# A change to a kernel

A Trainium2 kernel in Tile. Each change is traced through the code before it is run; then its result is given, and at the end why.

## The inputs

From the reference program:

~~~python
D_MODEL = 1024
BATCH = 1
SEQ = 512
DEPTH = 1
HEAD_DIM = 64
N_Q_HEADS = 8
N_KV_HEADS = 2
Q_GROUP = N_Q_HEADS // N_KV_HEADS
ATTN_WIDTH = N_Q_HEADS * HEAD_DIM
KV_WIDTH = N_KV_HEADS * HEAD_DIM
WINDOW = 128
ATTN_BLOCK = 128
ROPE_DIM = HEAD_DIM // 4
ROPE_THETA = 500000.0
N_G_HEADS = 8
G_HEAD_DIM = 64
GMLP_WIDTH = N_G_HEADS * G_HEAD_DIM
CHUNK = 128
MIX_WIDTH = ATTN_WIDTH + GMLP_WIDTH
IN_WIDTH = ATTN_WIDTH + 2 * KV_WIDTH + 2 * GMLP_WIDTH
SPLITS = (ATTN_WIDTH, ATTN_WIDTH + KV_WIDTH, ATTN_WIDTH + 2 * KV_WIDTH,
          ATTN_WIDTH + 2 * KV_WIDTH + GMLP_WIDTH)
N_EXPERTS = 32
TOP_K = 4
D_EXPERT = D_MODEL
SWIGLU_LIMIT = 7.0
SWIGLU_ALPHA = 1.702
EXPERT_BLOCK = 256
LN_EPS = 1e-5
DEEPNORM_ALPHA = (2.0 * DEPTH) ** 0.25
DEEPNORM_BETA = (8.0 * DEPTH) ** -0.25
kernel_name = "hybrid_swa_sink_gmlp_moe_deepnorm"
_first_inputs = setup_inputs
_narrow_inputs = setup_inputs
~~~

The reference program's inputs, by name, type and shape:

~~~text
x: float32 [1, 512, 1024]
positions: int32 [1, 512]
ln_in_g: float32 [1024]
ln_in_b: float32 [1024]
w_in: float32 [1, 1024, 1792]
b_in: float32 [1, 1792]
sinks: float32 [1, 8]
gn_g: float32 [1, 64]
gn_b: float32 [1, 64]
w_s: float32 [1, 8, 128, 128]
b_s: float32 [1, 8, 128]
w_out: float32 [1, 1024, 1024]
b_out: float32 [1, 1024]
ln1_g: float32 [1, 1024]
ln1_b: float32 [1, 1024]
w_router: float32 [1, 1024, 32]
b_router: float32 [1, 32]
w_gate_up: float32 [1, 32, 1024, 2048]
b_gate_up: float32 [1, 32, 2048]
w_down: float32 [1, 32, 1024, 1024]
b_down: float32 [1, 32, 1024]
ln2_g: float32 [1, 1024]
ln2_b: float32 [1, 1024]
~~~

## The kernel

This version passes the check below. Parts that the changes do not touch are left out, as marked.

~~~python
import math
from contextlib import ExitStack, contextmanager
import numpy as np
import concourse.bass as bass
import concourse.tile as tile
from concourse import mybir
from concourse._compat import with_exitstack
from concourse.masks import make_identity
F32 = mybir.dt.float32
F32R = mybir.dt.float32r
BF = mybir.dt.bfloat16
I32 = mybir.dt.int32
U32 = mybir.dt.uint32
U8 = mybir.dt.uint8
AF = mybir.ActivationFunctionType
OP = mybir.AluOpType
AX = mybir.AxisListType
PSUM = bass.MemoryType.PSUM
P = 128
D = 1024
S = 512
T = S // P
KT = D // P
HD = 64
NQ = 8
NKV = 2
E = 32
TOPK = 4
EPS = 1e-5
ALPHA = 2.0 ** 0.25
MAGIC = 12582912.0
NEG = -1e30
NRING_A = 3
NRING_B = 4
NSPLIT = 6
FM = 23
NPOOL = 6
LOOK = 4
INV_FREQ = [float(v) for v in np.float32(500000.0) ** (-np.arange(0, 16, 2, dtype=np.float32) / np.float32(16))]
def _bits(v, n):
    m, e = math.frexp(v)
    return math.ldexp(round(math.ldexp(m, n)), e - n)
# ... lines 43 to 52 left out
PIF = 3.1415925
PLAN = "L SS SS X SS SS X SS SS " + "L " * 13 + "SS SS"
@with_exitstack
def kernel_body(ctx: ExitStack, tc: tile.TileContext, x, pos, gb_in, w_in, b_in, sinks,
# ... lines 57 to 59 left out
    def rows(ap, n):
        return bass.AP(tensor=ap.tensor, offset=ap.offset, ap=[[0, P], [1, n]])
    const = ctx.enter_context(tc.tile_pool(name="const", bufs=1))
    ring = ctx.enter_context(tc.tile_pool(name="ring", bufs=NRING_A, reuse_waits="tile"))
    split = ctx.enter_context(tc.tile_pool(name="split", bufs=NSPLIT))
    dram = ctx.enter_context(tc.tile_pool(name="dram", bufs=1, space=bass.MemoryType.DRAM))
    h1d = dram.tile([S, D], F32, name="h1d")
    keep = ctx.enter_context(tc.tile_pool(name="keep", bufs=1))
    late = ExitStack()
    psp = ExitStack()
    ps = [psp.enter_context(tc.tile_pool(name="psp", bufs=1, space=PSUM))]
    def ps_pair(tag):
        return ps[0].tile([P, 2, 512], F32, name=tag)
    def ps_one():
        return ps[0].tile([P, 512], F32, name="accA", bufs=T)
    def ps_acc():
        return ps[0].tile([P, 2, 512], F32, name="acc", bufs=3)
    def ps_m():
        return ps[0].tile([P, 512], F32, name="misc", bufs=2)
    rings = [(ring, NRING_A)]
    turn = [0]
    def ring_tile(shape):
        if len(rings) == 1:
            return ring.tile(shape, F32, name="raw")
        i = turn[0]
        turn[0] = (i + 1) % (NRING_A + NRING_B)
        return rings[0 if i < NRING_A else 1][0].tile(shape, F32, name="raw")
    def load_w(src):
        raw = ring_tile([P, 4, 512])
        nc.sync.dma_start(out=raw, in_=src)
        return raw
    @contextmanager
    def in_order():
        traced = nc.cur_bb.bb.instructions
        n = len(traced)
        yield
        last = {}
        for i in traced[n:]:
            if i.engine in last:
                tc.add_manual_dep(i, last[i.engine].name, mybir.DependencyInfo(
                    mybir.DependencyClass.NoSync, mybir.DependencyReason.DATA), reason="in_order")
            last[i.engine] = i
    lo_turn = [0, 1 << 30, 3]
    def split_half(src, eng=None):
        hi = split.tile([P, 2, 512], F32R, name="hi")
        lo = split.tile([P, 2, 512], F32R, name="lo")
        nc.scalar.copy(out=hi, in_=src)
        lo_turn[0] += 1
        late_ = lo_turn[0] - lo_turn[1]
        eng = eng or nc.gpsimd if eng or 0 <= lo_turn[0] - FM < NPOOL or (lo_turn[0] % 5 in (1, 3) if late_ < 0 else late_ == lo_turn[2]) else nc.vector
        eng.tensor_sub(lo, src, hi)
        return hi, lo
    class Stream:
        def __init__(self):
            self.raw, self.parts, self.taken, self.done = [], {}, 0, 0
        def add(self, raw):
            self.raw.append(raw)
        def take(self, look=LOOK, eng=None):
            q = self.taken
            self.taken += 1
            while self.done <= q + look and self.done < 2 * len(self.raw):
                raw = self.raw[self.done // 2]
                self.parts[self.done] = split_half(raw[:, 2 * (self.done % 2):2 * (self.done % 2) + 2], eng)
                self.done += 1
            return self.parts.pop(q)
    stream = Stream()
    def neg_rsqrt(pool, dst, src, shape, scale, tag):
        w = pool.tile([P, 3] + shape, F32, name=tag, bufs=2)
        a, y, z = w[:, 0], w[:, 1], w[:, 2]
        vec = nc.vector
        vec.tensor_scalar(a, src, scale, EPS, op0=OP.mult, op1=OP.add)
# ... lines 131 to 140 left out
    def finish(pool, mv, n):
        rb = pool.tile([P, 2, n], F32, name="rb%d" % n, bufs=2)
        neg_rsqrt(pool, rb[:, 0], mv[:, :, 1], [n], 1.0, "nr%d" % n)
        nc.vector.tensor_mul(rb[:, 1], mv[:, :, 0], rb[:, 0])
        nc.vector.tensor_scalar(rb[:, 0], rb[:, 0], -1.0, None, op0=OP.mult)
        return rb[:, 0], rb[:, 1]
    ident = const.tile([P, P], F32)
    make_identity(nc, ident)
    hn = keep.tile([P, T, D], F32, name="hn")
    with ExitStack() as pc:
        def rpool(stack, name, bufs):
            return stack.enter_context(tc.tile_pool(name=name, bufs=bufs, side="right", reuse_waits="tile"))
# ... lines 153 to 160 left out
        gbt = pst.tile([16, P], F32, name="gbt")
        post = pst.tile([P, T], I32, name="post")
# ... lines 163 to 170 left out
        ones = pst.tile([P, P], F32, name="ones")
        nc.gpsimd.memset(ones, 1.0)
        mlow = pin.tile([P, P], F32, name="mlow")
        nc.gpsimd.affine_select(out=mlow, in_=ones, pattern=[[1, P]], compare_op=OP.is_ge, fill=0.0,
                                base=0, channel_multiplier=-1)
        mup = pin.tile([P, P], F32, name="mup")
        nc.gpsimd.affine_select(out=mup, in_=ones, pattern=[[-1, P]], compare_op=OP.is_gt, fill=0.0,
                                base=0, channel_multiplier=1)
        msel = pin.tile([P, P], U8, name="msel")
        tril = pin.tile([P, P], F32, name="tril")
# ... lines 181 to 183 left out
        inv = pst.tile([P, 8], F32, name="inv")
        for i in range(8):
            nc.gpsimd.memset(inv[:, i:i + 1], INV_FREQ[i])
        raw_kv = ring.tile([P, 4, 512], F32, name="raw")
# ... lines 188 to 190 left out
        bin_t = pin.tile([P, 768], F32, name="bin")
        nc.sync.dma_start(out=bin_t, in_=rows(b_in, 768))
        bg_raw = pst.tile([33, D], F32, name="bgr")
# ... lines 194 to 197 left out
        sink_t = pin.tile([P, NQ], F32, name="sink")
        bst = pin.tile([P, NQ], F32, name="bst")
        gng = pin.tile([P, HD], F32, name="gng")
        gnb = pin.tile([P, HD], F32, name="gnb")
        wst = pin.tile([P, NQ, P], F32, name="wst")
        for dst, src in ((sink_t, rows(sinks, NQ)), (bst, b_sT), (gng, rows(gn_g, HD)), (gnb, rows(gn_b, HD)), (wst, w_sT)):
# ... lines 204 to 206 left out
        bo = pin.tile([P, D], F32, name="bo")
# ... lines 208 to 215 left out
        for raw in raws:
# ... lines 217 to 219 left out
        gb = pst.tile([P, 2, KT], F32, name="gb")
        nc.vector.tensor_copy(gb.rearrange("p a k -> p (a k)"), gbp[:, 0:16])
        tT = pw.tile([P, 2, KT, S], F32R, name="tT")
        def split_T(src_p, k):
            nc.scalar.copy(out=tT[:, 0, k], in_=src_p)
            nc.vector.tensor_sub(tT[:, 1, k], src_p, tT[:, 0, k])
        def three(o, t, k, hi, lo, first, last):
            a = tT[:, 0, k, t * P:(t + 1) * P]
            b = tT[:, 1, k, t * P:(t + 1) * P]
            nc.tensor.matmul(o, lhsT=a, rhs=hi, start=first, stop=False)
            nc.tensor.matmul(o, lhsT=a, rhs=lo, start=False, stop=False)
            nc.tensor.matmul(o, lhsT=b, rhs=hi, start=False, stop=last)
        st = {}
        def bn(t, j):
            if t not in st:
                st[t] = wk.tile([P, 2, 6], F32, name="st%d" % t, bufs=1)
            nc.vector.bn_stats(st[t][:, j], hn[:, t, j * 512:(j + 1) * 512])
        def norm_in(ts):
            mv = wk.tile([P, len(ts), 2], F32, name="mv%d" % len(ts))
            for j, t in enumerate(ts):
                nc.vector.bn_aggr(mv[:, j], st[t])
            r, b = finish(wk, mv, len(ts))
            for j, t in enumerate(ts):
                nc.vector.tensor_scalar(hn[:, t], hn[:, t], r[:, j:j + 1], b[:, j:j + 1], op0=OP.mult, op1=OP.add)
        def turn_in(ts, q, eng):
# ... lines 245 to 248 left out
            hf = pst.tile([P, kn, n * P], F32, name="hf%d" % n, bufs=2)
# ... lines 250 to 266 left out
        def query(t, q):
            hi, lo = wq[q]
            for j in range(2):
                k = 2 * q + j
                three(accq[t], t, k, hi[:, j], lo[:, j], k == 0, k == KT - 1)
        def keyval(t, q):
            hi, lo = (w.rearrange("p a b -> p (a b)").rearrange("p (k n) -> p k n", n=256) for w in wkv[q])
            for j in range(4):
                k = 4 * q + j
                three(akv[:, t], t, k, hi[:, j], lo[:, j], k == 0, k == KT - 1)
        def rotary():
            posf = pst.tile([P, T], F32, name="posf")
            nc.gpsimd.tensor_copy(posf, post)
            ang = pst.tile([P, T, 8], F32, name="ang")
# ... lines 281 to 283 left out
            NA = T * 8
            trm = pst.tile([P, 3, NA], F32, name="trm")
            mq = pst.tile([P, 4, NA], F32, name="mq")
            v = nc.gpsimd
            pr = pst.tile([P, 3, NA], F32, name="pr")
            def mul_add(a, n, c):
                p = pr if len(a.shape) == 3 else pr[:, 0]
                v.tensor_scalar(p, n, c, None, op0=OP.mult)
                v.tensor_add(a, a, p)
            def rnd(dst, src, scale):
                v.tensor_scalar(dst, src, scale, MAGIC, op0=OP.mult, op1=OP.add)
                v.tensor_scalar(dst, dst, -MAGIC, None, op0=OP.add)
# ... lines 296 to 302 left out
            nred = pst.tile([P, 3, NA], F32, name="nred")
            def reduce(a, n):
                rnd(n, a, 1.0 / PI2)
                for cc in (C1, C2, C3):
                    mul_add(a, n, -cc)
# ... lines 308 to 318 left out
        with in_order():
# ... lines 320 to 330 left out
            query(0, 0)
            wq.append(stream.take(0, nc.gpsimd))
            wq.append(stream.take(0, nc.gpsimd))
            query(0, 1)
            lo = turn_in([1], 0, "v")
# ... lines 336 to 342 left out
            query(1, 0)
            wkv.append(stream.take(0, nc.vector))
            wkv.append(stream.take(0, nc.vector))
            angles = rotary()
            bn(3, 0)
# ... lines 348 to 355 left out
            sc = pin.tile([P, 2, T, 8], F32, name="sc")
# ... lines 357 to 362 left out
            bg = pin.tile([33, D], F32R, name="bg")
            nc.scalar.copy(out=bg, in_=bg_raw)
            nc.vector.tensor_sub(bg[32:33], bg_raw[32:33], bg[32:33])
            oner = pin.tile([33, P], F32R, name="oner")
            nc.scalar.copy(out=oner, in_=ones[0:33])
        p0.close()
        pa = pi.enter_context(ExitStack())
        att = rpool(pa, "att", 1)
        qk = pin.tile([P, T, 640], F32, name="qk")
        vt = pin.tile([P, T, 128], F32, name="vt")
        gu = pin.tile([P, T, 512], F32, name="gu")
        gv = pin.tile([P, T, 512], F32, name="gv")
        gvh = gv.rearrange("p t (h d) -> p t h d", d=HD)
        kT = att.tile([P, NKV, 2, S], F32R, name="kT")
        def rope(t0, c0, nh):
            ap = qk[:, t0:t0 + 2, c0:c0 + nh * HD].rearrange("p t (h d) -> p t h d", d=HD)
            sh = [P, 2, nh, 8]
            sb, cb = (sc[:, j, t0:t0 + 2, None, :].to_broadcast(sh) for j in range(2))
            r = pin.tile([P, 4] + sh[1:], F32, name="rp%d" % nh)
            a, b = ap[:, :, :, 0:8], ap[:, :, :, 8:16]
            nc.vector.tensor_mul(r[:, 0], a, cb)
            nc.vector.tensor_mul(r[:, 1], b, sb)
            nc.vector.tensor_mul(r[:, 2], b, cb)
            nc.vector.tensor_mul(r[:, 3], a, sb)
            nc.vector.tensor_sub(a, r[:, 0], r[:, 1])
            nc.vector.tensor_add(b, r[:, 2], r[:, 3])
        def bias_q(t):
            nc.vector.tensor_add(qk[:, t, 0:512], accq[t], bin_t[:, 0:512])
        def bias_kv(t):
            nc.vector.tensor_add(qk[:, t, 512:640], akv[:, t, 0:128], bin_t[:, 512:640])
            nc.vector.tensor_add(vt[:, t], akv[:, t, 128:256], bin_t[:, 640:768])
        def gating():
            for c, dst in ((512, gv), (0, gu)):
                acc = [ps_one() for _ in range(T)]
                for q in range(4):
                    hi, lo = stream.take()
                    for j in range(2):
                        k = q * 2 + j
                        for t in range(T):
                            if k == 0:
                                nc.tensor.matmul(acc[t], lhsT=oner, rhs=bg[:, c:c + 512], start=True, stop=False)
                            three(acc[t], t, k, hi[:, j], lo[:, j], False, k == KT - 1)
                            if k == KT - 1:
                                nc.scalar.activation(dst[:, t], acc[t], AF.Gelu)
                            yield
        fill = gating()
        def run(n):
            for _ in range(n):
                next(fill, None)
        H, hT_ = {}, {}
        def heads(n):
            kh = att.tile([P, NKV, 2, 2, HD], F32R, name="kh")
            kv = qk[:, n, 512:640].rearrange("p (g d) -> p g d", d=HD)
            for j in range(2):
                nc.scalar.copy(out=kh[:, :, 0, j], in_=kv)
                nc.vector.tensor_sub(kh[:, :, 1, j], kv, kh[:, :, 0, j])
            qh = att.tile([P, NQ, 2, HD], F32R, name="qh")
            qv = qk[:, n, 0:512].rearrange("p (h d) -> p h d", d=HD)
            nc.scalar.activation(qh[:, :, 0], qv, AF.Copy, scale=0.125)
            nc.vector.scalar_tensor_tensor(qh[:, :, 1], qv, 0.125, qh[:, :, 0], op0=OP.mult, op1=OP.subtract)
            H[n] = kh, qh
        def turn_k(n):
            khf = H[n][0].bitcast(F32)
            pt = ps_m()
            for g in range(NKV):
                for a in range(2):
                    i = g * 2 + a
                    nc.tensor.transpose(pt[:, i * P:(i + 1) * P], khf[:, g, a].rearrange("p a d -> p (a d)"), ident)
            nc.scalar.copy(out=kT[:, :, :, n * P:(n + 1) * P], in_=pt.rearrange("p (g a q) -> p g a q", g=2, a=2))
        def turn_q(n, g):
            qhf = H[n][1].bitcast(F32)
            pt = ps_m()
            for j in range(4):
                nc.tensor.transpose(pt[:, j * P:(j + 1) * P], qhf[:, g * 4 + j].rearrange("p a d -> p (a d)"), ident)
            qT = att.tile([P, 4, P], F32R, name="qT", bufs=2)
            nc.scalar.copy(out=qT, in_=pt.rearrange("p (h q) -> p h q", h=4))
            hT_[n, g] = qT
        A = {}
        def scores(n, g):
            sp = ps_pair("accD").rearrange("p a b -> p (a b)").rearrange("p (h j) -> p h j", j=256)
            k0, c0 = ((n - 1) * P, 0) if n else (0, P)
            for j in range(4):
                for a in range(2):
                    nc.tensor.matmul(sp[:, j, c0:256], lhsT=hT_[n, g][:, j], rhs=kT[:, g, a, k0:(n + 1) * P],
                                     start=a == 0, stop=a == 1)
            sb = att.tile([P, 4, P], F32, name="sb", bufs=2)
            if n:
                nc.scalar.copy(out=sb, in_=sp[:, :, 0:P])
            else:
                nc.gpsimd.memset(sb, NEG)
            A[n, g] = sp, sb
        def largest(n, g):
            sp, sb = A[n, g]
            nc.vector.copy_predicated(sb, msel[:, None, :].to_broadcast([P, 4, P]), sp[:, :, P:256])
            sm = att.tile([P, 5, 4], F32, name="sm", bufs=2)
            sk = sink_t[:, g * 4:g * 4 + 4]
            nc.vector.reduce_max(sm[:, 0], sb, axis=AX.X)
            nc.vector.tensor_tensor(sm[:, 0], sm[:, 0], sk, op=OP.max)
            nc.vector.tensor_scalar(sm[:, 1], sm[:, 0], -1.0, None, op0=OP.mult)
            nc.vector.tensor_add(sm[:, 2], sk, sm[:, 1])
            A[n, g] = sb, sm
        def exps(n, g):
            sb, sm = A[n, g]
            nc.scalar.activation(sm[:, 2], sm[:, 2], AF.Exp)
            for j in range(4):
                nc.scalar.activation(sb[:, j], sb[:, j], AF.Exp, bias=sm[:, 1, j:j + 1], scale=1.0,
                                     accum_out=sm[:, 3, j:j + 1])
        def turn_p(n, g):
            sb, sm = A[n, g]
            pt = ps_m()
            for j in range(4):
                nc.tensor.transpose(pt[:, j * P:(j + 1) * P], sb[:, j], ident)
            ptv = pt.rearrange("p (h q) -> p h q", h=4)
            pcur = att.tile([P, 4, P], F32, name="pcur", bufs=2)
            nc.vector.tensor_mul(pcur, ptv, mlow[:, None, :].to_broadcast([P, 4, P]))
            pprv = None
            if n:
                pprv = att.tile([P, 4, P], F32, name="pprv", bufs=2)
                nc.vector.tensor_mul(pprv, ptv, mup[:, None, :].to_broadcast([P, 4, P]))
            nc.vector.tensor_add(sm[:, 3], sm[:, 3], sm[:, 2])
            nc.vector.reciprocal(sm[:, 4], sm[:, 3])
            A[n, g] = pcur, pprv, sm
        def values(n, g):
            pcur, pprv, sm = A[n, g]
            po = ps_m()
            for j in range(4):
                if n:
                    nc.tensor.matmul(po[:, j * HD:(j + 1) * HD], lhsT=pprv[:, j],
                                     rhs=vt[:, n - 1, g * HD:(g + 1) * HD], start=True, stop=False)
                nc.tensor.matmul(po[:, j * HD:(j + 1) * HD], lhsT=pcur[:, j],
                                 rhs=vt[:, n, g * HD:(g + 1) * HD], start=not n, stop=True)
            A[n, g] = po, sm
        def weighted(n, g):
            po, sm = A.pop((n, g))
            nc.vector.tensor_tensor(qk[:, n, g * 256:(g + 1) * 256].rearrange("p (h d) -> p h d", d=HD),
                                    po[:, 0:256].rearrange("p (h d) -> p h d", d=HD),
                                    sm[:, 4, :, None].to_broadcast([P, 4, HD]), op=OP.mult)
        def gate_norm(t):
            gt = gvh[:, t:t + 2]
            gm = pin.tile([P, 2, 2, NQ], F32, name="gm")
            sq = pin.tile([P, 2, NQ, HD], F32, name="sq")
            nc.vector.reduce_sum(gm[:, 0], gt, axis=AX.X)
            nc.vector.tensor_scalar(gm[:, 0], gm[:, 0], 1.0 / HD, None, op0=OP.mult)
            nc.vector.tensor_tensor(gt, gt, gm[:, 0, :, :, None].to_broadcast([P, 2, NQ, HD]), op=OP.subtract)
            nc.scalar.activation(sq, gt, AF.Square)
            yield
            nc.vector.reduce_sum(gm[:, 1], sq, axis=AX.X)
            neg_rsqrt(pin, gm[:, 0], gm[:, 1], [2, NQ], 1.0 / HD, "nr8")
            nc.vector.scalar_tensor_tensor(gt, gt, -1.0, gm[:, 0, :, :, None].to_broadcast([P, 2, NQ, HD]),
                                           op0=OP.mult, op1=OP.mult)
            for j in range(2):
                nc.gpsimd.tensor_mul(gt[:, j], gt[:, j], gng[:, None, :].to_broadcast([P, NQ, HD]))
                nc.gpsimd.tensor_add(gt[:, j], gt[:, j], gnb[:, None, :].to_broadcast([P, NQ, HD]))
            yield
        def residual_in():
            nc.vector.tensor_scalar(gbb, gbb, ALPHA, None, op0=OP.mult)
            nc.gpsimd.tensor_add(gbb[:, 1], gbb[:, 1], bo)
            yield
            for t in range(T):
                nc.gpsimd.tensor_mul(hn[:, t], hn[:, t], gbb[:, 0])
                nc.gpsimd.tensor_add(hn[:, t], hn[:, t], gbb[:, 1])
                yield
        res = residual_in()
        gn = [gate_norm(0), gate_norm(2)]
        def slot(i):
            a, b = ((divmod(j, 2)) if 0 <= j < 2 * T else None for j in (i, i - 1))
            if b:
                turn_p(*b)
            if a:
                scores(*a)
            run(3)
            if a:
                largest(*a)
            if b:
                values(*b)
            if a:
                exps(*a)
            if b:
                weighted(*b)
            n = i // 2 + 1
            if n < T:
                if i % 2:
                    turn_k(n)
                    turn_q(n, 0)
                else:
                    heads(n)
            if a and not i % 2:
                turn_q(a[0], 1)
            run(5)
        with in_order():
            for t in (0, 1):
                bias_q(t)
# ... lines 555 to 571 left out
            for t in (2, 3):
                bias_kv(t)
            rope(2, 512, NKV)
            run(4)
            tri = nc.gpsimd.affine_select(out=wst, in_=wst, pattern=[[0, NQ], [1, P]], compare_op=OP.is_ge,
                                          fill=0.0, base=0, channel_multiplier=-1)
            for i in range(2 * T + 1):
                slot(i)
                if i >= 2:
                    next(res, None)
                if i >= 5:
                    next(gn[(i - 5) // 2], None)
            run(64)
            for g in range(2):
                pm = ps_pair("accD").rearrange("p a b -> p (a b)")
                for h in range(4 * g, 4 * g + 4):
                    pmv = pm[:, h % 4 * 256:h % 4 * 256 + 256].rearrange("p (t d) -> p t d", d=HD)
                    nc.tensor.matmul(pmv, lhsT=wst[:, h], rhs=gvh[:, :, h], start=True, stop=True)
                    gs = gu[:, :, h * HD:(h + 1) * HD]
                    nc.vector.scalar_tensor_tensor(gs, pmv, bst[:, h:h + 1], gs, op0=OP.add, op1=OP.mult)
            for _ in res:
                pass
        pa.close()
        for k in range(KT):
            pt = ps_m()
            for t in range(T):
                src = qk[:, t, k * P:(k + 1) * P] if k < 4 else gu[:, t, (k - 4) * P:(k - 3) * P]
                nc.tensor.transpose(pt[:, t * P:(t + 1) * P], src, ident)
            split_T(pt, k)
        pi.close()
        rt = ctx.enter_context(tc.tile_pool(name="rt", bufs=1, reuse_waits="tile"))
        ring_b = late.enter_context(tc.tile_pool(name="ringb", bufs=NRING_B, reuse_waits="tile"))
        rings.append((ring_b, NRING_B))
        wk2 = rpool(pc, "wk2", 2)
        l1 = [wk2.tile([P, D], F32, name="bc") for _ in range(2)]
# ... lines 607 to 609 left out
        wr = wk2.tile([P, KT, E], F32, name="wr", bufs=1)
        nc.sync.dma_start(out=wr, in_=w_router.rearrange("o (k p) e -> p (o k) e", p=P))
        brt = wk2.tile([P, E], F32, name="brt", bufs=1)
        nc.sync.dma_start(out=brt, in_=rows(b_router, E))
        wrh = wk2.tile([P, KT, 2, E], F32R, name="wrh", bufs=1)
        nc.scalar.copy(out=wrh[:, :, 0], in_=wr)
        nc.gpsimd.tensor_sub(wrh[:, :, 1], wr, wrh[:, :, 0])
        E2 = 2 * E
        def iota(tile_ap, n, base=0, cm=0):
            nc.gpsimd.iota(tile_ap, pattern=[[1, n]], base=base, channel_multiplier=cm,
                           allow_small_or_imprecise_dtypes=True)
        prow = rt.tile([P, 1], F32, name="prow")
        iota(prow, 1, cm=1)
        ie = rt.tile([P, E], F32, name="ie")
        iota(ie, E)
        slot1 = rt.tile([P, 2 * P], F32, name="slot1")
        nc.gpsimd.memset(slot1[:, 192:256], -1.0)
        iota(slot1[:, 0:192], 192, base=1)
        itok = rt.tile([P, S], F32, name="itok")
        iota(itok, S)
        oneb = rt.tile([P, P], BF, name="oneb")
        nc.gpsimd.memset(oneb, 1.0)
        before = rt.tile([P, P], BF, name="before")
        nc.gpsimd.affine_select(out=before, in_=oneb, pattern=[[1, P]], compare_op=OP.is_gt, fill=0.0,
                                base=0, channel_multiplier=-1)
        mhalf = rt.tile([P, 2, P], F32, name="mhalf")
        nc.gpsimd.memset(mhalf, 1.0)
        nc.gpsimd.memset(mhalf[:, 1, 64:P], 0.0)
        base = rt.tile([P, E], F32, name="base")
        nc.vector.tensor_scalar(base, ie, -1.0, float(E - 1), op0=OP.mult, op1=OP.add)
        nc.vector.memset(base[:, 0:1], 1.0e6)
        tmpc = rt.tile([P, 4], F32, name="tmpc")
# ... lines 642 to 648 left out
        zro = rt.tile([P, E], F32, name="zro")
        nc.gpsimd.memset(zro, 0.0)
        aux = rt.tile([P, T, E, 4], F32R, name="aux")
        aux0 = rt.tile([P, T, 4], F32R, name="aux0")
# ... lines 653 to 657 left out
        bt = rt.tile([P, D], F32R, name="bt")
        braw = wk2.tile([P, D], F32, name="braw", bufs=1)
        for j in range(4):
            nc.sync.dma_start(out=braw[j * E:(j + 1) * E], in_=b_gu[0, :, j // 2 * D:j // 2 * D + D])
        acc = [ps_one() for _ in range(T)]
        def first_half(t, k, hi, lo):
            three(acc[t], t, k, hi[:, k % 2], lo[:, k % 2], k == 0, k == KT - 1)
        for q in range(2):
            hi, lo = stream.take()
            for k in (2 * q, 2 * q + 1):
                for t in range(T):
                    first_half(t, k, hi, lo)
        sp2 = [stream.take(5 - q) for q in range(6)]
        G = keep.tile([P, T, E], F32, name="G")
        M2 = rt.tile([P, T, 4, E], BF, name="M2")
        for t in range(T):
            for k in range(4, KT):
                first_half(t, k, *sp2[(k - 4) // 2])
            o = ps_one() if t else ps_pair("accD")[:, 0]
            for k in range(KT):
                hi, lo = sp2[2 + k // 2]
                three(o, t, k, hi[:, k % 2], lo[:, k % 2], k == 0, k == KT - 1)
            q = wk2.tile([P, 4], F32, name="q1")
            for c, a in enumerate((acc[t], o)):
                h = hn[:, t, c * 512:(c + 1) * 512]
                nc.vector.scalar_tensor_tensor(h, a, 1.0, h, op0=OP.mult, op1=OP.add, accum_out=q[:, c:c + 1])
            nc.vector.tensor_scalar(q[:, 2:3], q[:, 0:1], q[:, 1:2], -1.0 / D, op0=OP.add, op1=OP.mult)
            junk = wk2.tile([P, D], BF, name="junk", bufs=1)
# ... lines 686 to 689 left out
            hT = wk2.tile([P, 2, KT, P], F32R, name="hT", bufs=1)
# ... lines 691 to 696 left out
            for c in range(2):
                pt = ps_m()
                for j in range(4):
                    k = c * 4 + j
                    nc.tensor.transpose(pt[:, j * P:(j + 1) * P], hn[:, t, k * P:(k + 1) * P], ident)
                pv = pt.rearrange("p (k q) -> p k q", k=4)
                ks = slice(c * 4, c * 4 + 4)
                nc.scalar.copy(out=hT[:, 0, ks], in_=pv)
                nc.vector.tensor_sub(hT[:, 1, ks], pv, hT[:, 0, ks])
                for k in range(c * 4, c * 4 + 4):
                    nc.tensor.matmul(pl[:, 0:2 * E], lhsT=hT[:, 0, k], rhs=wrh[:, k].rearrange("p a e -> p (a e)"),
                                     start=k == 0, stop=False)
                    nc.tensor.matmul(pl[:, 0:E], lhsT=hT[:, 1, k], rhs=wrh[:, k, 0], start=False, stop=k == KT - 1)
            lg = wk.tile([P, E], F32, name="lg")
            nc.vector.tensor_add(lg, pl[:, 0:E], brt)
            nc.vector.tensor_add(lg, lg, pl[:, E:2 * E])
            m8 = wk.tile([P, 8], F32, name="m8")
            i8 = wk.tile([P, 8], U32, name="i8")
            tk = wk.tile([P, 4, 4], F32, name="tk")
# ... lines 716 to 721 left out
            eq = wk.tile([P, 4, E], F32, name="eq")
# ... lines 723 to 729 left out
            if t == 1:
                nc.scalar.copy(out=bt, in_=braw)
                for j in (1, 3):
                    nc.gpsimd.tensor_sub(bt[j * E:(j + 1) * E], braw[j * E:(j + 1) * E], bt[j * E:(j + 1) * E])
    psp.close()
    ps[0] = ctx.enter_context(tc.tile_pool(name="ps", bufs=1, space=PSUM, reuse_waits="tile"))
    moe = late.enter_context(tc.tile_pool(name="moe", bufs=1, reuse_waits="tile"))
    mw = late.enter_context(tc.tile_pool(name="mw", bufs=2, reuse_waits="tile"))
# ... lines 738 to 741 left out
    steps = []
    for i, w in enumerate(words):
        if i == 0:
            steps.append((0, "L", 0))
# ... lines 746 to 752 left out
    for r, w, _ in steps:
        cap[r] = {"X": 192, "L": 128, "S": 64}[w]
    pp = ps_m()
    for t in range(T):
        o = pp[:, t * E:(t + 1) * E]
        nc.tensor.matmul(o, lhsT=before, rhs=M2[:, t, 0], start=True, stop=t == 0)
        for u in range(t):
            nc.tensor.matmul(o, lhsT=oneb, rhs=M2[:, u, 0], start=False, stop=u == t - 1)
    tab = moe.tile([P, 3, T, E], F32R, name="tab")
# ... lines 762 to 767 left out
    vpos = moe.tile([P, T, E], F32, name="vpos")
    perm = moe.tile([P, E], F32, name="perm")
    permr = moe.tile([E, E], F32R, name="permr")
    order = keep.tile([1, E], I32, name="order")
    over = keep.tile([1, E + 1], I32, name="over")
    god = dram.tile([P, T, E], F32, name="god")
    def routing():
# ... lines 775 to 782 left out
        cc = moe.tile([P, 2], F32, name="cc")
        nc.vector.tensor_copy(cc[:, 0:1], pc_[:, 0:1])
        nc.vector.scalar_tensor_tensor(cc[:, 1:2], cc[:, 0:1], float(E), tmpc[:, 2:3], op0=OP.mult, op1=OP.add)
        rowk = moe.tile([P, E], F32, name="rowk")
# ... lines 787 to 794 left out
    def tables():
        trt = mw.tile([E, 3, S], F32R, name="y")
# ... lines 797 to 807 left out
        pv = pg[:, 0:3 * T * E].rearrange("p (j t e) -> p j t e", j=3, t=T)
# ... lines 809 to 812 left out
        capr = mw.tile([P, E], F32, name="capr", bufs=1)
# ... lines 814 to 817 left out
        gover = mw.tile([P, T, E], F32, name="sh", bufs=1)
        nc.vector.tensor_tensor(gover, vpos, capr[:, None, :].to_broadcast([P, T, E]), op=OP.is_gt)
        ovs = mw.tile([P, E], F32, name="capr2", bufs=1)
# ... lines 821 to 824 left out
        ovt = mw.tile([1, 1], F32, name="ovt", bufs=1)
        nc.vector.reduce_sum(ovt, pg[0:1, 0:E], axis=AX.X)
        nc.vector.tensor_copy(over[:, E:E + 1], ovt)
        gsum = mw.tile([P, T, E], F32, name="oh", bufs=1)
# ... lines 829 to 832 left out
    def residual():
        wdn = mw.tile([3 * E, S], F32R, name="sh", bufs=1)
        braw = mw.tile([3 * E, D], F32, name="sg")
        for j in range(3):
            nc.gpsimd.dma_start(out=braw[j * E:(j + 1) * E], in_=b_dn[0])
        bdn = mw.tile([3 * E, D], F32R, name="y")
        nc.scalar.copy(out=bdn, in_=braw)
        nc.vector.tensor_sub(bdn[E:E2], braw[E:E2], bdn[E:E2])
        gl = mw.tile([P, T, 3, E], F32, name="oh", bufs=1)
# ... lines 842 to 858 left out
    def expert(i):
        r = steps[i][0]
        if i == 0:
            return 0
        if r not in regs:
            regs[r] = nc.sync.value_load(order[0:1, r:r + 1], min_val=0, max_val=E - 1)
        return regs[r]
    def fetch(i, j):
        e = expert(i)
        raw = ring_tile([P, 4, 512])
        sel = e if i == 0 else bass.ds(e, 1)
        if j < 8:
            c, k = divmod(j, 4)
            src = guv[0, e, k, :, :, c] if i == 0 else guv[0, sel, k, :, :, c].rearrange("o p q g j -> p (o q) g j")
            nc.sync.dma_start(out=raw.rearrange("p (q g) j -> p q g j", g=2), in_=src)
        else:
            src = dnv[0, e, j - 8] if i == 0 else dnv[0, sel, j - 8].rearrange("o p n -> p (o n)")
            nc.sync.dma_start(out=raw.rearrange("p a b -> p (a b)"), in_=src)
        stream.add(raw)
    def fetch_cols(i, c):
        raw = ring_tile([P, 4, 512])
        for j in range(2):
            src = dnv[0, bass.ds(expert(i), 1), 2 + j].rearrange("o p (q d) -> p (o q) d", q=2)
            nc.sync.dma_start(out=raw[:, 2 * j:2 * j + 2], in_=src[:, :, c * 512:(c + 1) * 512])
        stream.add(raw)
    XT, XG, SL, YH = {}, {}, {}, {}
    def prep(u):
        r, off, pair = u
        first = u == (0, 0, False)
        oh = mw.tile([P, T, P], F32R, name="oh", bufs=1)
# ... lines 889 to 901 left out
        sl = mw.tile([P, 4], F32, name="sl", bufs=5)
        idx = mw.tile([P, 1], I32, name="idx", bufs=2)
# ... lines 904 to 909 left out
        xg = mw.tile([P, D], F32, name="xg", bufs=1)
# ... lines 911 to 914 left out
    def prep_t(u):
        pair = u[2]
        xg = XG.pop(u)
        xT = mw.tile([P, KT, 2, P], F32R, name="xT")
        XT[u] = xT
        for c in range(2):
            pt = ps_m()
            for j in range(4):
                k = c * 4 + j
                nc.tensor.transpose(pt[:, j * P:(j + 1) * P], pick(xg, k), ident)
            split_pair(xT, c, pt, pair)
            yield
    def pick(ap, k):
        a = (k // 2) * 2 * P + k % 2
        return ap[:, a:a + 2 * P - 1:2]
    def split_pair(dst, c, pt, pair):
        ks = slice(c * 4, c * 4 + 4)
        if pair:
            pv = pt.rearrange("p (k m s) -> p k m s", k=4, m=2)
            dv = dst[:, ks].rearrange("p k m (a s) -> p k m a s", a=2)
            nc.scalar.copy(out=dv[:, :, :, 0], in_=pv)
            nc.vector.tensor_sub(dv[:, :, :, 1], pv, dv[:, :, :, 0])
        else:
            pv = pt.rearrange("p (k s) -> p k s", k=4)
            nc.scalar.copy(out=dst[:, ks, 0], in_=pv)
            nc.vector.tensor_sub(dst[:, ks, 1], pv, dst[:, ks, 0])
    def scatter(u):
        sh = mw.tile([P, S], F32R, name="sh", bufs=1)
# ... lines 943 to 955 left out
    def pump():
        clock[0] += 1
        for ent in side:
            if ent[1] <= clock[0]:
                try:
                    ent[1] = clock[0] + (next(ent[0]) or 0)
                except StopIteration:
                    side.remove(ent)
                    return pump()
                return
    def drain(g):
        for _ in g:
            pass
    def drain_all():
        while side:
            drain(side.pop(0)[0])
    def chain(gs):
        for g in gs:
            yield from g
    def units(i):
        r, w, m = steps[i]
        if w == "X":
            return [(r, 0, False), (r, P, True)]
        if w == "L":
            return [(r, 0, False)]
        return [(r - m, 0, True)]
    def mms(outs, src, pair, hs, ls, first, last):
        for o, h, l in zip(outs, hs, ls):
            st = src[0]
            nc.tensor.matmul(o, lhsT=st, rhs=h, start=first, stop=False)
            nc.tensor.matmul(o, lhsT=st, rhs=l, start=False, stop=last and pair)
        if not pair:
            for o, h in zip(outs, hs):
                nc.tensor.matmul(o, lhsT=src[1], rhs=h, start=False, stop=last)
    first = prep((0, 0, False))
# ... lines 991 to 995 left out
    NS = len(steps)
# ... lines 997 to 1005 left out
    def fetch_next():
        if todo:
            i, j = todo.pop(0)
            if i < NS - 1 or j < 10:
                fetch(i, j)
            else:
                fetch_cols(i, j - 10)
    for _ in range(12):
        fetch_next()
    state = {}
    def begin(i):
        r, w, m = steps[i]
        us = units(i)
        sels = {}
        for pair in sorted({u[2] for u in us}):
            sels[pair] = mw.tile([P, P], F32R, name="sel%d" % pair, bufs=1)
            nc.vector.tensor_scalar(sels[pair], mhalf[:, int(pair)], perm[:, r:r + 1], None, op0=OP.mult)
        state[i] = dict(us=us, sels=sels, pend=[], hT={}, dn=None)
# ... lines 1024 to 1026 left out
    def load_group(u):
        n = groups.index(u)
        if u not in XG:
            yield from prep(u)
            yield 6
        yield from prep_t(u)
        if n + 1 < len(groups):
            yield from prep(groups[n + 1])
# ... lines 1035 to 1037 left out
        w, (_, w1, m1) = steps[i][1], steps[i + 1]
# ... lines 1039 to 1048 left out
    def swiglu(i, accs, c):
        r, w, m = steps[i]
        st = state[i]
        for u, acc in zip(st["us"], accs):
            pair = u[2]
            n_ = 64 if pair else P
            g = mw.tile([P, 2, 512], F32, name="sg")
# ... lines 1056 to 1065 left out
            def tr(u=u, g=g, pair=pair, n_=n_):
                pt = ps_m()
                for j in range(4):
                    nc.tensor.transpose(pt[:, j * n_:(j + 1) * n_], pick(g[0:n_, 1], j), ident[0:n_, 0:n_])
                pv = pt[:, 0:4 * n_].rearrange("p (k s) -> p k s", k=4)
                d = [mw.tile([P, 4, P], F32R, name="hT%d" % c, bufs=3) for _ in range(1 if pair else 2)]
                st["hT"][u, c] = d
                hi, lo = (d[0][:, :, 0:64], d[0][:, :, 64:128]) if pair else d
                nc.scalar.copy(out=hi, in_=pv)
                nc.vector.tensor_sub(lo, pv, hi)
# ... lines 1076 to 1084 left out
        waiting = st if c else state.get(i - 1, {"pend": []})
# ... lines 1086 to 1120 left out
    def settle(left=0):
        while len(scat) > left:
            ent = scat.pop(0)
            if ent in side:
                side.remove(ent)
                drain(ent[0])
    def output(i, u, a, y, c, end=False):
        m = steps[i][2]
        h = slice(0, P)
        if u[2]:
            h, o = slice(m * 64, m * 64 + 64), slice(64 - m * 64, 128 - m * 64)
            if end:
                ys = mw.tile([P, 1, 512], F32, name="sg")
            else:
                ys = mw.tile([P, 1, 512], F32, name="ys", bufs=1)
# ... lines 1136 to 1141 left out
    def y_tile(i, u):
        if steps[i][1:] != ("S", 1):
            settle(1)
            YH[u] = mw.tile([P, 2, 2, 512], F32R, name="y")
        return YH[u]
    def outputs(i):
        for u, a in zip(state[i]["us"], state[i]["dn"]):
            y = y_tile(i, u)
            for c in (slice(0, 1), slice(1, 2)) if u[2] else (slice(0, 2),):
                output(i, u, a[:, c], y, c)
            if steps[i][1:] != ("S", 0):
                scat.append([scatter(u), 0])
                side.append(scat[-1])
        state.pop(i - 1, None)
    ov = out.rearrange("o (t p) d -> p (o t) d", p=P)
    def norm_params():
        gb2 = ring.tile([P, 4, 512], F32, name="raw").rearrange("p a b -> p (a b)").rearrange("p (a d) -> p a d", d=D)
        nc.sync.dma_start(out=gb2[:, 0], in_=rows(ln2_g, D))
        nc.sync.dma_start(out=gb2[:, 1], in_=rows(ln2_b, D))
        nc.gpsimd.tensor_scalar(gb2[:, 0], gb2[:, 0], -1.0, None, op0=OP.mult)
        return gb2
    def norm_out(sums, gb2):
        q = rt.tile([P, 2, T], F32, name="q2")
        zs = [ring.tile([P, 4, 512], F32, name="raw") for _ in range(2)]
# ... lines 1166 to 1171 left out
        for ts in ((0, 1), (2, 3)):
# ... lines 1173 to 1187 left out
    def ending():
# ... lines 1189 to 1195 left out
        sh = mw.tile([P, S], F32R, name="sh", bufs=1)
        nc.vector.tensor_scalar(sh, itok, SL[u][:, 0:1], None, op0=OP.is_equal)
        acc, y = st["dn"], y_tile(i, u)
        n = 64 if u[2] and u[1] else P
        sums = rt.tile([P, T, 2], F32, name="sum2")
        def place(t, c):
            pt = ps_m()
            for j in range(2):
                nc.tensor.matmul(pt, lhsT=sh[0:n, t * P:(t + 1) * P], rhs=y[0:n, j, c], start=j == 0, stop=j == 1)
            h = hn[:, t, c * 512:(c + 1) * 512]
            nc.vector.scalar_tensor_tensor(h, pt, 1.0, h, op0=OP.mult, op1=OP.add, accum_out=sums[:, t, c:c + 1])
# ... lines 1207 to 1241 left out
    some = nc.values_load(over[0:1, E:E + 1], min_val=0, max_val=S * TOPK)
    with tc.If(some > 0), ExitStack() as po:
        ob = po.enter_context(tc.tile_pool(name="ob", bufs=1))
        ow = po.enter_context(tc.tile_pool(name="ow", bufs=2))
        xa = ob.tile([P, 2, KT, S], F32R, name="xa")
        ha = ob.tile([P, 2, KT, S], F32R, name="ha")
        for t in range(T):
            xt = ow.tile([P, D], F32, name="xt")
# ... lines 1250 to 1257 left out
        with tc.For_i(0, E, 1) as rv:
            more = nc.values_load(over[0:1, bass.ds(rv, 1)], min_val=0, max_val=S)
            with tc.If(more > 0):
                ev = nc.sync.value_load(order[0:1, bass.ds(rv, 1)], min_val=0, max_val=E - 1)
                gcol = ow.tile([P, T], F32, name="gcol")
                nc.sync.dma_start(out=gcol, in_=god[:, :, bass.ds(rv, 1)].rearrange("p t o -> p (t o)"))
                def dense(src, c, k, raw_src, accs):
                    raw = ow.tile([P, 512], F32, name="raw2")
                    nc.sync.dma_start(out=raw.rearrange("p (g j) -> p g j", j=raw_src.shape[-1]), in_=raw_src)
                    hi = ow.tile([P, 512], F32R, name="hi2")
                    lo = ow.tile([P, 512], F32R, name="lo2")
# ... lines 1269 to 1276 left out
                for c in range(4):
                    br = ow.tile([P, 2, 256], F32, name="br")
# ... lines 1279 to 1283 left out
                    for t in range(T):
                        g = ow.tile([P, 2, 256], F32, name="g2")
# ... lines 1286 to 1305 left out
        sums = ob.tile([P, T, 2], F32, name="sums")
        nc.vector.reduce_sum(sums, hn.rearrange("p t (c d) -> p t c d", c=2), axis=AX.X)
        norm_out(sums, norm_params())
_OUT = (1, 512, 1024)
def _layout(i):
    i = {k: np.asarray(v) for k, v in i.items()}
    a = {
        "x": i["x"], "pos": i["positions"].reshape(T, P).T,
        "gb_in": np.concatenate([i["ln_in_g"].reshape(KT, P), i["ln_in_b"].reshape(KT, P)]),
        "w_in": i["w_in"], "b_in": i["b_in"], "sinks": i["sinks"], "gn_g": i["gn_g"], "gn_b": i["gn_b"],
        "w_sT": i["w_s"][0].transpose(2, 0, 1), "b_sT": i["b_s"][0].T,
        "w_out": i["w_out"], "b_out": i["b_out"], "ln1_g": i["ln1_g"], "ln1_b": i["ln1_b"],
        "w_router": i["w_router"], "b_router": i["b_router"], "w_gu": i["w_gate_up"], "b_gu": i["b_gate_up"],
        "w_dn": i["w_down"], "b_dn": i["b_down"], "ln2_g": i["ln2_g"], "ln2_b": i["ln2_b"],
    }
    return {k: np.ascontiguousarray(v) for k, v in a.items()}
def kernel(**inputs):
# ... lines 1323 to 1326 left out
    for name, a in _layout(inputs).items():
        arrays[f"in_{name}_dram"] = a
        args.append(nc.dram_tensor(f"in_{name}_dram", a.shape, mybir.dt.from_np(a.dtype), kind="ExternalInput").ap())
    args.append(nc.dram_tensor("out_0_dram", _OUT, F32, kind="ExternalOutput").ap())
# ... lines 1331 to 1335 left out
~~~

## The check

Each version is built for the chip and then run in the instruction-level simulator with its race detector on. The run must end, and the outputs must be finite and agree with the reference within bounds. A version can fail by a data race, a semaphore race, a deadlock, NaN or inf, wrong values, a read of memory that it has not written, or a refusal by the build. The simulator fills memory that was never written with NaN and refuses most reads of bytes that still belong to an earlier tile. Tile gives a tile its slot at its first write; tiles of one tag take their slots in the order in which the code first writes them, while other ready work may be reordered; a deadlock over slots is found when the kernel is built.

## Change 1, to the kernel above

~~~diff
--- before.py
+++ after.py
@@ -35,6 +35,9 @@
 NSPLIT = 6
 FM = 23
 NPOOL = 6
+PRE = 2
+F1 = 3
+F2 = 6
 LOOK = 4
 INV_FREQ = [float(v) for v in np.float32(500000.0) ** (-np.arange(0, 16, 2, dtype=np.float32) / np.float32(16))]
 def _bits(v, n):
@@ -405,6 +408,37 @@
                             if k == KT - 1:
                                 nc.scalar.activation(dst[:, t], acc[t], AF.Gelu)
                             yield
+            acc = [ps_one() for _ in range(T)]
+            parts = [stream.take() for _ in range(2)]
+            first.extend((acc, parts))
+            for t in range(3):
+                turn_out(t, 0)
+                yield
+            for g in range(2):
+                pm = ps_pair("accD").rearrange("p a b -> p (a b)")
+                for h in range(4 * g, 4 * g + 4):
+                    pmv = pm[:, h % 4 * 256:h % 4 * 256 + 256].rearrange("p (t d) -> p t d", d=HD)
+                    nc.tensor.matmul(pmv, lhsT=wst[:, h], rhs=gvh[:, :, h], start=True, stop=True)
+                    gs = gu[:, :, h * HD:(h + 1) * HD]
+                    nc.vector.scalar_tensor_tensor(gs, pmv, bst[:, h:h + 1], gs, op0=OP.add, op1=OP.mult)
+                    yield
+            for t in range(3):
+                for k in range(4):
+                    out_half(t, k)
+                    yield
+        first = []
+        def turn_out(t, k0):
+            src = gu if k0 else qk
+            pt = ps_m()
+            for k in range(4):
+                nc.tensor.transpose(pt[:, k * P:(k + 1) * P], src[:, t, k * P:(k + 1) * P], ident)
+            pv = pt.rearrange("p (k q) -> p k q", k=4)
+            ks, ts = slice(k0, k0 + 4), slice(t * P, (t + 1) * P)
+            nc.scalar.copy(out=tT[:, 0, ks, ts], in_=pv)
+            nc.vector.tensor_sub(tT[:, 1, ks, ts], pv, tT[:, 0, ks, ts])
+        def out_half(t, k, parts=None):
+            hi, lo = (parts or first[1])[k % 4 // 2]
+            three(first[0][t], t, k, hi[:, k % 2], lo[:, k % 2], k == 0, k == KT - 1)
         fill = gating()
         def run(n):
             for _ in range(n):
@@ -530,7 +564,7 @@
                 turn_p(*b)
             if a:
                 scores(*a)
-            run(3)
+            run(F1)
             if a:
                 largest(*a)
             if b:
@@ -548,7 +582,7 @@
                     heads(n)
             if a and not i % 2:
                 turn_q(a[0], 1)
-            run(5)
+            run(F2)
         with in_order():
             for t in (0, 1):
                 bias_q(t)
@@ -572,32 +606,26 @@
             for t in (2, 3):
                 bias_kv(t)
             rope(2, 512, NKV)
-            run(4)
+            run(PRE)
             tri = nc.gpsimd.affine_select(out=wst, in_=wst, pattern=[[0, NQ], [1, P]], compare_op=OP.is_ge,
                                           fill=0.0, base=0, channel_multiplier=-1)
             for i in range(2 * T + 1):
                 slot(i)
-                if i >= 2:
+                if i < 3:
                     next(res, None)
-                if i >= 5:
-                    next(gn[(i - 5) // 2], None)
+                elif i < 7:
+                    next(gn[(i - 3) // 2], None)
+                else:
+                    next(res, None)
+            turn_out(3, 0)
             run(64)
-            for g in range(2):
-                pm = ps_pair("accD").rearrange("p a b -> p (a b)")
-                for h in range(4 * g, 4 * g + 4):
-                    pmv = pm[:, h % 4 * 256:h % 4 * 256 + 256].rearrange("p (t d) -> p t d", d=HD)
-                    nc.tensor.matmul(pmv, lhsT=wst[:, h], rhs=gvh[:, :, h], start=True, stop=True)
-                    gs = gu[:, :, h * HD:(h + 1) * HD]
-                    nc.vector.scalar_tensor_tensor(gs, pmv, bst[:, h:h + 1], gs, op0=OP.add, op1=OP.mult)
+            for k in range(4):
+                out_half(3, k)
+            for t in range(T):
+                turn_out(t, 4)
             for _ in res:
                 pass
         pa.close()
-        for k in range(KT):
-            pt = ps_m()
-            for t in range(T):
-                src = qk[:, t, k * P:(k + 1) * P] if k < 4 else gu[:, t, (k - 4) * P:(k - 3) * P]
-                nc.tensor.transpose(pt[:, t * P:(t + 1) * P], src, ident)
-            split_T(pt, k)
         pi.close()
         rt = ctx.enter_context(tc.tile_pool(name="rt", bufs=1, reuse_waits="tile"))
         ring_b = late.enter_context(tc.tile_pool(name="ringb", bufs=NRING_B, reuse_waits="tile"))
@@ -659,26 +687,18 @@
         braw = wk2.tile([P, D], F32, name="braw", bufs=1)
         for j in range(4):
             nc.sync.dma_start(out=braw[j * E:(j + 1) * E], in_=b_gu[0, :, j // 2 * D:j // 2 * D + D])
-        acc = [ps_one() for _ in range(T)]
-        def first_half(t, k, hi, lo):
-            three(acc[t], t, k, hi[:, k % 2], lo[:, k % 2], k == 0, k == KT - 1)
-        for q in range(2):
-            hi, lo = stream.take()
-            for k in (2 * q, 2 * q + 1):
-                for t in range(T):
-                    first_half(t, k, hi, lo)
         sp2 = [stream.take(5 - q) for q in range(6)]
         G = keep.tile([P, T, E], F32, name="G")
         M2 = rt.tile([P, T, 4, E], BF, name="M2")
         for t in range(T):
             for k in range(4, KT):
-                first_half(t, k, *sp2[(k - 4) // 2])
+                out_half(t, k, sp2)
             o = ps_one() if t else ps_pair("accD")[:, 0]
             for k in range(KT):
                 hi, lo = sp2[2 + k // 2]
                 three(o, t, k, hi[:, k % 2], lo[:, k % 2], k == 0, k == KT - 1)
             q = wk2.tile([P, 4], F32, name="q1")
-            for c, a in enumerate((acc[t], o)):
+            for c, a in enumerate((first[0][t], o)):
                 h = hn[:, t, c * 512:(c + 1) * 512]
                 nc.vector.scalar_tensor_tensor(h, a, 1.0, h, op0=OP.mult, op1=OP.add, accum_out=q[:, c:c + 1])
             nc.vector.tensor_scalar(q[:, 2:3], q[:, 0:1], q[:, 1:2], -1.0 / D, op0=OP.add, op1=OP.mult)
~~~

### Trace

1. The diff, hunk by hunk.
 - Constants `PRE = 2`, `F1 = 3`, `F2 = 6`.
 - `gating()` gets a tail: four `accA` tiles, two stream parts, `turn_out(t, 0)` for t 0..2 (tag `misc`, `qk`, `tT`), the spatial gate on `accD` (`wst`, `gv`, `gu`), then `out_half` for t 0..2.
 - New `first`, `turn_out`, `out_half`.
 - `slot`: `run(3)` becomes `run(F1)`, `run(5)` becomes `run(F2)`.
 - `run(4)` becomes `run(PRE)`; the steps of `res` and `gn` move; the gate loop leaves the end of the block; `turn_out(3, 0)`, `out_half(3, k)` and `turn_out(t, 4)` come in.
 - The transpose loop after `pa.close()` goes.
 - `first_half` goes; `out_half(t, k, sp2)` and `first[0][t]` replace it.

2. Trips of the generator. The old part yields 2 * 4 * 2 * 4 = 64 times. `gv` (c = 512) is complete at call 32, `gu` at call 64. Call 65 makes `acc` and `parts` and runs `turn_out(0, 0)`; calls 66 and 67 run `turn_out` for t = 1 and 2. Call 68 makes the first `pm` and does head 0; calls 69 to 71 do heads 1 to 3. Call 72 makes the second `pm` (g = 1), and calls 73 to 75 finish it. Calls 76 to 87 are the twelve `out_half`.

3. Calls against slots. Lines 555 to 571 are left out and may hold `run` calls; their total is named U, at least 0. `run(PRE)` brings the count to 2 + U. Each slot makes 3 + 6 = 9 calls. Slot 0 makes calls 3..11 + U, slot 3 ends at 38 + U, slot 6 ends at 65 + U. In slot 7, `run(F1)` makes 66..68 + U and `run(F2)` makes 69..74 + U. Slot 8 makes 75..83 + U.

4. Does `gate_norm` see a complete `gv`? It starts after slot 3, call 38, and `gv` is complete at 32. `gn[(i - 3) // 2]` gives gn[0] at i = 3, 4 and gn[1] at i = 5, 6; each generator has two yields, so both are through after slot 6, at call 65 + U. The gate matmul starts at call 68. For U up to 2 that read comes after the norms; a larger U would read unfinished columns. The unseen lines decide only that case.

5. Does `turn_out(t, 0)` read finished attention? `weighted(2, 1)` runs in slot 6, since b = divmod(5, 2), before `run(F2)`. `turn_out(2, 0)` is call 67, in slot 7 for U = 0. `weighted(3, 1)` is in slot 8, and `turn_out(3, 0)` stands after the loop. It closes for U = 0.

6. Is `tT` overwritten too early? It holds the transposed input that `three` reads until call 64. The first `turn_out` is call 65, and its `nc.scalar.copy(out=tT...)` follows those matmuls in trace order, so the tracked write-after-read orders it.

7. Banks. `psp` has `accA` with 4 slots of one bank, `accD` with one slot of two banks, `misc` with 2 slots: 8 banks. `ps_pair(tag)` names no bufs and the pool has `bufs=1`, so `accD` has one slot. Until now `pm` was made after all slots. It now falls inside the slots, beside `sp = ps_pair("accD")` of `scores`. Can a `pm` be first written while an `sp` still has a reader to come?

8. Slot 7 with U = 0. a = divmod(7, 2) = (3, 1), b = (3, 0). Trace order:
 - `turn_p(3, 0)`.
 - `scores(3, 1)`: eight matmuls write `sp` in the only `accD` slot; `nc.scalar.copy(out=sb, in_=sp[:, :, 0:P])` reads it.
 - `run(F1)`: calls 66, 67 and 68. Call 68 makes `pm` with tag `accD`; its first write is `nc.tensor.matmul(pmv, lhsT=wst[:, h], ...)`, followed on VectorE by `scalar_tensor_tensor(gs, pmv, ...)`.
 - `largest(3, 1)`: `copy_predicated(sb, ..., sp[:, :, P:256])` on VectorE, the last reader of `sp`.

9. Can the scheduler hoist the `copy_predicated`? The whole loop is inside `with in_order()`, which walks the traced instructions and gives each an edge to the previous one of its engine. So on VectorE the head-0 `scalar_tensor_tensor` must precede `copy_predicated`. The chain: the `scalar_tensor_tensor` needs the head-0 matmul; that matmul needs the `accD` slot; the slot needs the release of `sp`; the release needs `copy_predicated`; `copy_predicated` must follow the `scalar_tensor_tensor`. The cycle is closed, and no second slot breaks it.

10. Does an unseen U save it? For U = 1 or 2, call 68 still falls in slot 7's `run(F1)`, which covers 66 + U to 68 + U. For U = 3 to 5, the first `pm` starts in slot 6's `run(F2)` and has heads left when `scores(3, 1)` wants the slot. PE then waits for reads of `pm` by later heads whose matmuls are behind it on the same engine: also a cycle. For U = 6 the first pair ends with slot 6, and the second `pm` opens at call 72, in slot 7's `run(F1)`. In general the two pairs span 8 consecutive calls, a `run(F2)` window holds 6, and each window of slots 0 to 6 is followed by a `scores` and a `run(F1)`. Only finishing all 75 calls before slot 0, or starting after slot 7's `run(F1)`, would escape; the latter would need 68 > 68 + U, which is false.

11. Remaining places. Splits: the two `parts` plus look-ahead 4 make 6 live tiles, equal to `NSPLIT`; the parts are used up before `sp2` needs more. `accA`: the four out tiles are made after the Gelu reads of call 64, and the later `ps_one` at t = 1 takes the slot that t = 0 has read. `misc`: each `turn_out` writes and reads its tile at once. `first` is rebound by `first = prep(...)` only after the last `first[0][t]`. The final `out_half(t, k, sp2)` indexes `k % 4 // 2`, which is 0 or 1, as `(k - 4) // 2` did.

12. Weighing. The slot cycle on `accD` in slot 7 holds on every schedule, because the `in_order` edges fix VectorE's order, and a slot deadlock is found when the kernel is built. The reading of unfinished `gv` for a large U is only possible and would be met later. The forecast is a deadlock over the single `accD` slot.

Verdict before the run: it deadlocks (chance of passing: 4 in 100).

### Result

The version deadlocked.

~~~text
DeadlockException: Deadlock detected!
Tile hi_1628 (needed by I-1630, InstTensorCopy from kernel.py::109) is waiting for a slot of tag 'hi' (without tag= or offset=, a tile's tag is its name) of pool 'split' (bufs=6); all of that tag's slots are held by hi_1011, hi_1071, hi_1177, hi_1267, hi_1331, hi_1335.
Tile accD_1402 (needed by I-1403, InstMatmult from kernel.py::421) is waiting for a slot of tag 'accD' (without tag= or offset=, a tile's tag is its name) of pool 'psp' (bufs=1); all of that tag's slots are held by accD_1377.
Tile raw_2173 (needed by I-2174, InstDMACopy from kernel.py::893) is waiting for a slot of tag 'raw' (without tag= or offset=, a tile's tag is its name) of pool 'ring' (bufs=3); all of that tag's slots are held by raw_159, raw_2169, raw_2171.
If the tiles on a line above must be live at the same time, raise bufs= for their tag or give some of them another tag.
  line 1351, in kernel: with tile.TileContext(nc) as tc:
~~~

## Trying a fix

Steps 8 and 9 found it: `accD_1402` is the `pm` of call 68, and `accD_1377` is the `sp` of `scores(3, 1)`. The `hi` and `raw` lines follow from the stall. The gate needs PSUM that stays open across no yield, so `misc` suits every call count.

~~~diff
--- before.py
+++ after.py
@@ -416,7 +416,6 @@
                 yield
             for g in range(2):
-                pm = ps_pair("accD").rearrange("p a b -> p (a b)")
                 for h in range(4 * g, 4 * g + 4):
-                    pmv = pm[:, h % 4 * 256:h % 4 * 256 + 256].rearrange("p (t d) -> p t d", d=HD)
+                    pmv = ps_m()[:, 0:256].rearrange("p (t d) -> p t d", d=HD)
                     nc.tensor.matmul(pmv, lhsT=wst[:, h], rhs=gvh[:, :, h], start=True, stop=True)
                     gs = gu[:, :, h * HD:(h + 1) * HD]
~~~

Each head now writes and reads its own `misc` tile within one call, so no gate tile waits for a later instruction. No `run` stands between `values` and `weighted`, so every earlier `misc` tile has its reader traced before the next one. The pool stays at 8 banks, and the call counts do not move. What remains is a second fault behind the deadlock, in the early `res` steps or in left-out lines; neither looks likely. Chance of passing: 87 in 100.

The patched version passed the check.

The pass confirms that the gate's `accD` tile caused the deadlock; nothing was run on a chip. The patch cures it. Each head now borrows a `misc` tile, sharing two slots with the attention, and the four-head PSUM tile is given up. "misc suits every call count" holds for slots only: step 4's large U would still read unfinished `gv`. "needs" is too strong: a pair opened after slot 7's `largest` closes no cycle.

## Why change 1 failed

A tag with one slot gives it to the next tile only after the last use of the tile before, and `in_order()` fixes the order of the reads on VectorE. A gate tile of tag `accD` opened between `scores` and `largest` cannot meet both: its own read must come before the read that frees its slot.

In the passing kernel the gate lines stood after all slots and `run(64)`, so each `sp` had had its last read.

On a chip. The build stops while the instructions are being ordered, so no program exists and nothing reaches a chip.

The trace in hindsight. Steps 8 and 9 decided it. The call counts of steps 2 and 3 hold on a recount. Steps 3, 4, 5 and 10 carried U for the left-out lines. The ids fit U = 0: exactly two `turn_out` lie between `scores(3, 1)` and the gate's tile. That also closes step 4's doubt about unfinished `gv`, since call 68 follows the norms. The patched version keeps the gate at call 68 and changes only its PSUM tiles.

To carry over. When work is moved into a generator interleaved with other code under forced per-engine order, find each tag whose slots may all be held at the call where the new tile is first written, and the tiles that hold them. Then ask whether the last use of every one of these tiles is itself ordered behind a use of the new tile, as it is when it is traced later on an engine that must first serve the new tile.
